# A change to a kernel

A Trainium2 kernel in raw Bass. Each change is traced through the code before it is run; then its result is given, and at the end why.

## The inputs

From the reference program:

~~~python
D_MODEL = 1024
BATCH = 1
SEQ = 1024
DEPTH = 1
D_MIX = D_MODEL
S5_WIDTH = D_MIX // 2
S5_GROUP = 16
S5_GROUPS = S5_WIDTH // S5_GROUP
S5_STATE = 64
S5_MAX_RE = -1e-4
DN_HEADS = 4
DN_HEAD_DIM = 128
DN_WIDTH = DN_HEADS * DN_HEAD_DIM
DN_CONV = 5
DN_CHUNK = 64
IN_COLS = S5_WIDTH + 4 * DN_WIDTH + 4 * DN_HEADS
N_EXPERT_GROUPS = 4
EXPERTS_PER_GROUP = 8
N_EXPERTS = N_EXPERT_GROUPS * EXPERTS_PER_GROUP
TOP_K = 2
D_EXPERT = 512
MOE_BLOCK = 128
NORM_EPS = 1e-6
kernel_name = 'hybrid_s5_gdn_hier_moe_encoder'
~~~

The reference program's inputs, by name, type and shape:

~~~text
x: float32 [1, 1024, 1024]
norm_mix: float32 [1, 1024]
w_in: float32 [1, 1024, 2576]
s5_lam_re: float32 [1, 2, 32, 64]
s5_lam_im: float32 [1, 2, 32, 64]
s5_log_dt: float32 [1, 2, 32]
s5_b_re: float32 [1, 2, 32, 64, 16]
s5_b_im: float32 [1, 2, 32, 64, 16]
s5_c_re: float32 [1, 2, 32, 16, 64]
s5_c_im: float32 [1, 2, 32, 16, 64]
s5_d: float32 [1, 512]
s5_w_glu: float32 [1, 512, 512]
s5_b_glu: float32 [1, 512]
gdn_conv_w: float32 [1, 5, 1536]
gdn_a_log: float32 [1, 2, 4]
gdn_dt_bias: float32 [1, 2, 4]
gdn_norm_w: float32 [1, 128]
w_out: float32 [1, 1024, 1024]
norm_ffn: float32 [1, 1024]
router_w_group: float32 [1, 1024, 4]
router_b_group: float32 [1, 4]
router_w_expert: float32 [1, 4, 1024, 8]
router_b_expert: float32 [1, 4, 8]
expert_w_gate: float32 [1, 32, 1024, 512]
expert_w_up: float32 [1, 32, 1024, 512]
expert_w_down: float32 [1, 32, 512, 1024]
norm_final: float32 [1024]
~~~

## The kernel

This version passes the check below. Parts that the changes do not touch are left out, as marked.

~~~python
from contextlib import ExitStack, contextmanager
import math
import concourse.bass as bass
from concourse import mybir
F32 = mybir.dt.float32
F32R = mybir.dt.float32r
I32 = mybir.dt.int32
U32 = mybir.dt.uint32
ALU = mybir.AluOpType
ACT = mybir.ActivationFunctionType
AX = mybir.AxisListType
P = 128
D = 1024
L = 1024
KT = D // P
TT = L // P
H = 4
# ... lines 18 to 20 left out
NG = 32
# ... lines 22 to 25 left out
NP5 = NG // 2
IN_COLS = 2576
EPS = 1e-6
NEXP = 32
# ... lines 30 to 36 left out
class Steps:
    def __init__(self, eng, sem):
        self.eng, self.sem, self.n = eng, sem, 0
    def __call__(self, ins):
        self.n += 1
        ins.then_inc(self.sem, 1)
        return self.n
    def done(self, n=None):
        self.eng.wait_ge(self.sem, self.n if n is None else n)
class Core:
# ... lines 47 to 49 left out
    def sb(self, name, shape, dt=F32, side="left"):
        return self.stack.enter_context(self.nc.sbuf_tensor(name, shape, dt, side=side))
    def ps(self, name, shape, dt=F32):
        return self.stack.enter_context(self.nc.psum_tensor(name, shape, dt))
    def sem(self, name):
        self.sems.append(self.nc.alloc_semaphore(name))
        return self.sems[-1]
# ... lines 57 to 60 left out
def constants(core):
    c = {}
    c["ident"] = core.sb("ident", [P, P])
    c["ones"] = core.sb("ones", [P, P])
# ... lines 65 to 77 stand in the diff
                            pattern=[[-1, P]], channel_multiplier=1))
    for i, lv in enumerate((4, 5)):
        s, n = 2 ** lv, P // 2 ** (lv + 1)
        for d in range(2):
            v = c["level"][d][:, i, :].rearrange("p (m a s) -> p m a s", m=n, a=2)
            step(pool.memset(c["level"][d][:, i, :], 0.0))
            step.done()
            half = v[:, :, d, :]
            ones = one.rearrange("p (m a s) -> p m a s", m=n, a=2)[:, :, 0, :]
            lo = s if d == 0 else 0
            step(pool.affine_select(out=half, in_=ones, compare_op=ALU.is_ge, fill=0.0, base=-lo,
                                    pattern=[[-2 * s, n], [0, s]], channel_multiplier=1))
            step.done()
            step(pool.affine_select(out=half, in_=half, compare_op=ALU.is_ge, fill=0.0, base=lo + s - 1,
                                    pattern=[[2 * s, n], [0, s]], channel_multiplier=-1))
            step.done()
    near = c["diag16"][:].rearrange("p (b j) -> p b j", j=16)
    step(pool.affine_select(out=near, in_=one.rearrange("p (b j) -> p b j", j=16), compare_op=ALU.is_ge, fill=0.0,
                            base=0, pattern=[[-16, 8], [0, 16]], channel_multiplier=1))
# ... lines 97 to 102 stand in the diff
    q_rows = core.sb("q_rows", [P, TT, DW])
    work = core.sb("conv_work", [P, 2 * (L + 4) + 2 * L])
    convin = work[:, 0:2 * (L + 4)].rearrange("p (a n) -> p a n", a=2)
    acc = work[:, 2 * (L + 4):].rearrange("p (a n) -> p a n", a=2)
    u_raw = work[:, 0:KT * S5W].rearrange("p (k n) -> p k n", k=KT)
    uS = work[:, 0:NG * T5 * GC].rearrange("p (g n) -> p g n", g=NG)
    act_t = core.sb("conv_silu", [P, L])
    z_rows = act_t[:].rearrange("p (a n) -> p a n", a=2)
    sq = core.sb("square", [P, 9 * P])
    factor = core.sb("block_factors", [P, 16, 16])
    along = core.sb("block_rows", [P, 4, 16])
# ... lines 114 to 120 stand in the diff
    ss = core.sb("x_ss", [P, TT])
    ms = core.sb("x_ms", [P, TT])
    rs = core.sb("x_rs", [P, TT])
    nss = core.sb("qk_ss", [P, 2, H, TT])
# ... lines 125 to 130 stand in the diff
    tr_ps = core.ps("turn_ps", [P, 2, 2, 512])
    bank = [tr_ps[:, n // 2, n % 2, :] for n in range(4)]
    names = ("made par_ld cw_ld x_sq x_ms x_rt x_h x_tr h_hi h_lo w_hi w_lo step z_eaten projected projected_out "
             "cw_turned cw_out first_half convolved silu turned rows_out squared summed qk_ss qk_rt scaled scaled_act back back_out "
# ... lines 135 to 146 stand in the diff
    ZH = ZC // 2
# ... lines 148 to 154 stand in the diff
    def piece(n):
        if n < KT - 1:
# ... lines 157 to 159 left out
        if n < CONV:
            k = n - KT
            return early[:, k * D:(k + 1) * D].rearrange("p (w n) -> p w n", w=2)
# ... lines 163 to 187 left out
    with nc.Block() as block:
        @block.sync
        def _(sp):
            def load_conv(j):
                if j < 2:
                    t5.stages_free(sp)
                else:
# ... lines 195 to 208 stand in the diff
                t5.store_E(sp, u)
            load_conv(0)
            load_conv(1)
            g.spill(sp)
            for t, d, ch, lane in first_steps:
                for i, src in enumerate((g_dram[d], g_dram[2])):
# ... lines 215 to 219 left out
            sp.wait_ge(made, 1)
# ... lines 221 to 240 left out
                sp.dma_start(x_dram[t, 1 - d, d], inv[lane:lane + 32, 0:256]).then_inc(S["x_st"], 16)
                sp.dma_start(x_dram[t, d, d], inv_t[lane:lane + 32, :]).then_inc(S["x_st"], 16)
# ... lines 243 to 252 stand in the diff
            pool.memset(inv, 0.0).then_inc(S["inv_made"], 1)
            pool.wait_ge(S["inv_made"], 1)
            pool.memset(inv.rearrange("p (a b) -> p a b", b=17)[:, :, 0:1], 1.0).then_inc(S["inv_made"], 1)
# ... lines 256 to 270 stand in the diff
                return pe.matmul(dst, left(1), right(0), start=False, stop=k == KT - 1)
# ... lines 272 to 277 stand in the diff
                    if t == 0:
                        pe.wait_ge(S["w_lo"], k + 1)
                    for half in range(2):
                        mm = three(mm_ps[:, t % 2, half, 0:ZH], lambda w: hT[w][:, k, t * P:(t + 1) * P],
                                   lambda w: piece(k)[:, w, half * ZH:half * ZH + ZH], k)
# ... lines 283 to 298 stand in the diff
                    if t == 0:
                        pe.wait_ge(S["w_lo"], KT + k + 1)
# ... lines 301 to 308 stand in the diff
            def turn(j):
                pe.wait_ge(S["silu"], j + 1)
                if j:
                    pe.wait_ge(S["rows_out"], j)
                for t in range(TT):
                    mm = pe.transpose(tr_ps[:, 0, t // 4, (t % 4) * P:(t % 4 + 1) * P],
                                      act_t[:, t * P:(t + 1) * P], c["ident"][:])
                if 4 <= j < 8:
                    mm = keys_by_keys(j - 4)
                mm.then_inc(S["turned"], 1)
# ... lines 319 to 346 left out
            for j in range(NJ):
# ... lines 348 to 369 left out
                if j >= 1:
                    turn(j - 1)
# ... lines 372 to 375 left out
            back(7)
# ... lines 377 to 391 stand in the diff
                    act.wait_ge(S["projected"], TT)
# ... lines 393 to 403 left out
            def z_out(t):
                act.wait_ge(S["projected"], t + 1)
                if t >= 2:
                    act.wait_ge(z_st[t % 2], 16 * (t // 2))
                act.activation(z_rows[:, t % 2, 0:ZH], mm_ps[:, t % 2, 0, 0:ZH], ACT.Silu)
                act.activation(z_rows[:, t % 2, ZH:], mm_ps[:, t % 2, 1, 0:DW - ZH], ACT.Silu)
                act.activation(out["ab"][:, t, :], mm_ps[:, t % 2, 1, DW - ZH:ZH], ACT.Copy
                               ).then_inc(S["projected_out"], 1)
                act.wait_ge(S["projected_out"], t + 1)
                act.dma_start(z_dram[t], z_rows[:, t % 2, :]).then_inc(z_st[t % 2], 16)
            def u_out(t):
                act.wait_ge(S["projected"], TT + t + 1)
# ... lines 416 to 444 stand in the diff
            z_out(5)
            t5.twiddle(act, 1)
            z_out(6)
# ... lines 448 to 463 stand in the diff
            g.factors(act)
# ... lines 465 to 467 left out
            u_out(6)
            u_out(7)
            for m in range(NG // 4):
                t5.u_out(act, m)
# ... lines 472 to 512 left out
            for j in range(NJ - 1):
# ... lines 514 to 548 left out
                if j in (4, 8):
                    w = j // 4 - 1
                    act.wait_ge(S["qk_ss"], w + 1)
                    act.activation(nrt[:, w], nss[:, w], ACT.Sqrt).then_inc(S["qk_rt"], 1)
                if j == 9:
                    act.wait_ge(S["n_sq"], 1)
                    act.activation(along[:, 3, :], along[:, 2, :], ACT.Sqrt).then_inc(S["n_rt"], 1)
# ... lines 556 to 572 left out
                               tr_ps[:, 0, half].rearrange("p (t n) -> p t n", n=P), ACT.Copy
                               ).then_inc(S["rows_out"], 1)
# ... lines 575 to 583 stand in the diff
                                             in1=hT[0][:, k, dst].bitcast(F32), op0=ALU.mult, op1=ALU.subtract
                                             ).then_inc(S["h_lo"], 1)
            def lo_weights(n):
                dve.wait_ge(S["w_hi"], n + 1)
                dve.tensor_tensor(piece(n)[:, 1], raw_piece(n), piece(n)[:, 0].bitcast(F32), ALU.subtract
                                  ).then_inc(S["w_lo"], 1)
            for half in range(2):
                ts = slice(4 * half, 4 * half + 4)
                dve.wait_ge(S["x_sq"], 4 * half + 4)
                dve.tensor_scalar(ms[:, ts], ss[:, ts], 1.0 / D, EPS, ALU.mult, ALU.add).then_inc(S["x_ms"], 1)
                dve.wait_ge(S["x_rt"], half + 1)
# ... lines 595 to 617 stand in the diff
            t5.make_E(dve, 2)
            t5.make_E(dve, 3)
# ... lines 620 to 623 left out
            lo_weights(CONV)
            lo_weights(CONV + 1)
# ... lines 626 to 631 left out
            dve.wait_ge(S["cw_out"], 1)
# ... lines 633 to 636 left out
            for j in range(NJ - 1):
# ... lines 638 to 705 left out
                if j == 10:
                    blocks.join(dve, base)
                    blocks.turn(dve, inv_t).then_inc(S["based"], 1)
# ... lines 709 to 724 left out
        return Core(nc, s).sb(name, shape, dt, side=side)
# ... lines 726 to 735 left out
def fill_expert_rows(sp, c, y_dram, filled, part, parts):
    n = L * 2 // P
    rows = y_dram[n * P:, :].rearrange("(b p) (r c) -> p b r c", p=P, c=P)
    for b in range(part, rows.shape[1], parts):
        ones = c["ones"][:].rearrange("p (r c) -> p r c", r=1).broadcast_to([P, D // P, P])
        sp.dma_start(rows[:, b], ones).then_inc(filled, 16)
class gates:
    def __init__(self, core, c, a, out, tb, bank, g_dram):
        self.c, self.a, self.tb, self.bank, self.g_dram = c, a, tb, bank, g_dram
        self.gT = core.sb("gate_sums_turned", [8 * TT, 3, P])
        self.rows_out = core.sem("gate_rows_out")
# ... lines 747 to 750 left out
        self.ld, self.v, self.s, self.m = (core.sem("gate_" + n) for n in ("ld", "dve", "act", "pe"))
        self.xa, self.xb = out["ab"][:, :, 0:8], out["ab"][:, :, 8:16]
    def sync(self, sp):
        for i, name in enumerate(("gdn_dt_bias", "gdn_a_log")):
            sp.dma_start(self.par[:, i, :], self.a[name].rearrange("o d h -> o (d h)").partition_broadcast(P)
                         ).then_inc(self.ld, 16)
    def begin(self, dve):
        self.step = Steps(dve, self.v)
        dve.wait_ge(self.ld, 32)
# ... lines 760 to 762 left out
        t1, par, step = self.t1, self.par, self.step
# ... lines 764 to 768 left out
        step(dve.scalar_tensor_tensor(out=self.tb["g"][:], in0=t1[:], scalar=-1.0,
                                      in1=par[:, 1:2, :].broadcast_to([P, TT, 8]),
                                      op0=ALU.mult, op1=ALU.mult))
    def totals(self, dve):
        tb, step, bank = self.tb, self.step, self.bank
# ... lines 774 to 805 left out
    def sums(self, pe):
# ... lines 807 to 817 left out
        pe.transpose(self.bank[0:8 * TT, 3 * P:4 * P], self.tb["beta"][:].rearrange("p t h -> p (t h)"),
                     self.c["ident"][:]).then_inc(self.m, 1)
# ... lines 820 to 844 left out
class block_inverses:
# ... lines 846 to 878 left out
    def turn(self, dve, turned):
        return dve.tensor_copy(turned.rearrange("p (r c) -> p r c", c=16), self.x16.rearrange("p c r -> p r c"))
def delta_net(nc, core, c, a, out, tb, o_sum, a_dram, x_dram, g_dram, s5_dram, x1, tab_ld):
# ... lines 882 to 894 left out
    half = core.sb("blocks_half", [NB, 64])
# ... lines 896 to 901 left out
    S = {n: [core.sem(f"dn_{n}{d}") for d in range(2)] for n in names}
    gb_ld = [[core.sem(f"dn_gb_ld{d}{s}") for s in range(2)] for d in range(2)]
    based, base_step, x_out = core.sem("dn_based"), core.sem("dn_base_step"), core.sem("dn_x_out")
# ... lines 905 to 924 left out
    with nc.Block() as block:
# ... lines 926 to 1068 left out
        def _(dve):
# ... lines 1070 to 1074 left out
            def invert_blocks(t):
# ... lines 1076 to 1082 left out
                blocks.turn(dve, inv_t[:]).then_inc(based, 1)
# ... lines 1084 to 1253 left out
def s5_cooked(flat):
    parts, at = {}, 0
    for name, n in COOKED:
        parts[name] = flat[:, at:at + n]
        at += n
    for name in ("B", "C"):
        parts[name] = parts[name].rearrange("p (i j q) -> p i j q", i=2, q=GC)
    parts["pw"] = parts["pw"].rearrange("p (i k j) -> p i k j", i=2, k=T5 + 1)
    parts["npi"] = parts["npi"].rearrange("p (k j) -> p k j", k=T5 + 1)
    return parts
class s5_discretised:
    def __init__(self, core, c, a, space, results, rho, banks):
        DJ = 2 * NP5
        self.c, self.a, self.banks, self.rho = c, a, banks, rho
# ... lines 1268 to 1275 left out
        self.Cn = BC[:, 2 * DJ * GC:].rearrange("p (i n) -> p i n", i=8)
        self.raw = take(3 * P)[0:DJ].rearrange("p (i n) -> p i n", i=3)
        self.ldt = take(2)[0:DJ]
        self.lam = take(3 * DJ).rearrange("p (i n) -> p i n", i=3)
        self.s = take(17 * DJ).rearrange("p (i n) -> p i n", i=17)
        self.cooked = results[:, 0:COOKED_COLS]
        self.tmp = results[:, COOKED_COLS:COOKED_COLS + DJ * GC]
        self.ld, self.v, self.acts, self.m, self.ev = (
            core.sem("s5d_" + n) for n in ("ld", "dve", "act", "pe", "c_out"))
        self.made = {n: core.sem("s5d_made_" + n) for n in ("ar", "theta", "cooked")}
    N_LD = 2 + 1 + 2 + 16
    RE, DTC, AR, TH, TN, EM, EE, SN, SH, DR, DI, MM, T1, T2, QR, QI, TAU = range(17)
    def loads(self, eng):
        a, ld = self.a, self.ld
        for i, n in enumerate(("s5_lam_re", "s5_lam_im")):
            eng.dma_start(self.raw[:, i, :], a[n][0].rearrange("d (j a) n -> (d j) (a n)", a=2)).then_inc(ld, 16)
        eng.dma_start(self.ldt, a["s5_log_dt"][0].rearrange("d (j a) -> (d j) a", a=2)).then_inc(ld, 16)
        for i, n in enumerate(("s5_b_re", "s5_b_im")):
            eng.dma_start(self.B[:, i], a[n][0].rearrange("d (j a) n q -> (a n) (d j) q", a=2)).then_inc(ld, 16)
        for i, n in enumerate(("s5_c_re", "s5_c_im")):
            for d in range(2):
                for half in range(2):
                    src = a[n][0, d].rearrange("(h j a) p n -> h a j p n", h=2, a=2)[half]
# ... lines 1299 to 1318 stand in the diff
            act.activation(s[:, self.DTC], lam[:, 2], ACT.Exp).then_inc(self.acts, 1)
        elif part == 1:
            act.wait_ge(self.made["ar"], 1)
            act.activation(s[:, self.TN], s[:, self.AR], ACT.Tanh, scale=0.5).then_inc(self.acts, 1)
        elif part == 2:
            act.wait_ge(self.made["theta"], 1)
            act.activation(s[:, self.SN], s[:, self.TH], ACT.Sin).then_inc(self.acts, 1)
# ... lines 1326 to 1332 stand in the diff
                act.activation(C[:, ri, dj:dj + 8, :], self.banks[1 + i // 4][:, (i % 4) * P:(i % 4 + 1) * P]
                               .rearrange("p (j q) -> p j q", q=GC), ACT.Copy).then_inc(self.ev, 1)
    def first(self, dve):
        self.step = Steps(dve, self.v)
        dve.wait_ge(self.ld, 16 * self.N_LD)
# ... lines 1338 to 1344 stand in the diff
        def ew(dst, x, y, op, mark=None, n=1):
            step.done()
            if mark is None:
                step(TTo(dst, x, y, op))
            else:
                TTo(dst, x, y, op).then_inc(made[mark], 1)
                dve.wait_ge(made[mark], n)
        dve.wait_ge(self.acts, 2)
        step(dve.tensor_scalar(s[:, RE], lam[:, 0], -1e-4, None, ALU.min))
        ew(s[:, AR], s[:, RE], s[:, DTC], ALU.mult, "ar")
# ... lines 1355 to 1360 left out
        step(STT(out=s[:, TH], in0=s[:, T1], scalar=-6.28125, in1=s[:, TH], op0=ALU.mult, op1=ALU.add))
        step.done()
        step(STT(out=s[:, TH], in0=s[:, T1], scalar=-(TWO_PI - 6.28125), in1=s[:, TH],
                 op0=ALU.mult, op1=ALU.add))
        step.done()
        dve.tensor_scalar(s[:, TH], s[:, TH], 3.141592, -3.141592, ALU.min, ALU.max).then_inc(made["theta"], 1)
        dve.wait_ge(made["theta"], 1)
# ... lines 1368 to 1371 left out
        dve.wait_ge(self.acts, 3)
# ... lines 1373 to 1377 left out
        step(STT(out=s[:, EM], in0=s[:, TN], scalar=2.0, in1=s[:, T2], op0=ALU.mult, op1=ALU.mult))
        step.done()
        step(dve.tensor_scalar(s[:, EE], s[:, EM], 1.0, None, ALU.add))
        dve.wait_ge(self.acts, 5)
        step.done()
        step(STT(out=s[:, T1], in0=s[:, SH], scalar=-2.0, in1=s[:, SH], op0=ALU.mult, op1=ALU.mult))
# ... lines 1384 to 1393 left out
        ew(s[:, T1], s[:, DR], s[:, RE], ALU.mult)
        ew(s[:, T2], s[:, DI], lam[:, 1], ALU.mult)
        ew(s[:, T1], s[:, T1], s[:, T2], ALU.add)
        ew(s[:, QR], s[:, T1], s[:, MM], ALU.mult)
        ew(s[:, T1], s[:, DI], s[:, RE], ALU.mult)
        ew(s[:, T2], s[:, DR], lam[:, 1], ALU.mult)
        ew(s[:, T1], s[:, T1], s[:, T2], ALU.subtract)
        ew(s[:, QI], s[:, T1], s[:, MM], ALU.mult)
# ... lines 1402 to 1407 stand in the diff
        step(dve.tensor_copy(out["pw"][:, 1, 1, :], s[:, DI]))
        tmp = self.tmp[:, 0:4 * DJ].rearrange("p (k n) -> p k n", k=4)
        for w in (1, 2, 4):
            xr = out["pw"][:, 0, w:w + 1, :].broadcast_to([P, w, DJ])
            xi = out["pw"][:, 1, w:w + 1, :].broadcast_to([P, w, DJ])
            yr, yi = out["pw"][:, 0, 1:w + 1, :], out["pw"][:, 1, 1:w + 1, :]
            zr, zi = out["pw"][:, 0, w + 1:2 * w + 1, :], out["pw"][:, 1, w + 1:2 * w + 1, :]
            ew(zr, xr, yr, ALU.mult)
            ew(tmp[:, 0:w], xi, yi, ALU.mult)
            ew(zr, zr, tmp[:, 0:w], ALU.subtract)
# ... lines 1418 to 1431 left out
        dve.tensor_scalar(out["npi"], out["pw"][:, 1], -1.0, None, ALU.mult).then_inc(made["cooked"], 1)
# ... lines 1433 to 1443 left out
class s5_tables:
    HJ = NP5 // 2
    def __init__(self, core, c, a, s5, q_rows, kv, signed, stages, tmp, tr_ps, dram):
        self.core, self.c, self.a, self.s5, self.dram = core, c, a, s5, dram
# ... lines 1448 to 1450 left out
        self.banks = [tr_ps[:, n // 2, n % 2, :] for n in range(4)]
# ... lines 1452 to 1465 left out
        self.S = {n: core.sem("s5t_" + n) for n in names}
        self.turned, self.turned_out, self.kernel_out = (self.S[n] for n in ("turned", "turned_out", "kernel_out"))
        self.a_st, self.g_st = ([core.sem(f"s5t_{n}{i}") for i in range(2)] for n in ("angles_out", "G_out"))
        self.e_st = [core.sem(f"s5t_E_out{i}") for i in range(len(self.stage))]
        self.u_st = [core.sem(f"s5t_u_out{i}") for i in range(2)]
# ... lines 1471 to 1487 left out
    def powers(self, d, hf, ri, n, reverse):
        x = self.k5["npi"][:, 0:n, self.js(d, hf)] if ri == 2 else self.k5["pw"][:, ri, 0:n, self.js(d, hf)]
        if reverse:
            x = x[:, ::-1, :]
        return x.rearrange("p k (j o) -> p j k o", o=1).broadcast_to([P, self.HJ, n, GC])
# ... lines 1493 to 1495 left out
    def loads(self, pool):
        pool.dma_start(self.Dc[:], self.a["s5_d"][0].rearrange("(j r) -> r j", r=P)).then_inc(self.S["ld"], 16)
# ... lines 1498 to 1502 left out
        S = self.S
# ... lines 1504 to 1534 left out
    def turn_E(self, pe, u):
        S = self.S
        pe.wait_ge(S["E_made"], u + 1)
        if u:
            pe.wait_ge(S["turned_out"], 4 * u)
        for b in range(4):
            for x in range(4):
                j, ri = 2 * b + x // 2, x % 2
                mm = pe.transpose(self.banks[b][:, x * P:(x + 1) * P],
                                  self.e_pair(u)[ri][:, j * P:(j + 1) * P], self.c["ident"][:])
            mm.then_inc(S["turned"], 1)
# ... lines 1546 to 1552 left out
        S = self.S
# ... lines 1554 to 1566 left out
    def E_out(self, act, u):
        S = self.S
        for n in range(4 * u, 4 * u + 4):
            slot, turn = n % len(self.stage), n // len(self.stage)
            act.wait_ge(S["turned"], n + 1)
            if turn:
                act.wait_ge(self.e_st[slot], 16 * turn)
            act.activation(self.stage[slot], self.banks[n % 4], ACT.Copy).then_inc(S["turned_out"], 1)
    def u_out(self, act, m):
        S = self.S
        act.wait_ge(S["turned"], 17 + m)
        act.activation(self.q_rows[:, 512 * m:512 * m + 512], self.banks[m % 4], ACT.Copy).then_inc(S["turned_out"], 1)
# ... lines 1579 to 1589 left out
        dst = self.dram[8 * half:8 * half + 8, :, S5_U:S5_COLS]
# ... lines 1591 to 1596 left out
    def twiddle(self, act, u):
        S = self.S
        sn, cs = self.a_pair(u)
        act.wait_ge(S["angles"], u + 1)
# ... lines 1601 to 1606 left out
        S = self.S
# ... lines 1608 to 1626 left out
        S = self.S
        self.step = step = Steps(dve, S["v"])
        step(dve.memset(self.half_pi[:], math.pi / 2))
        step(dve.tensor_reduce(self.dm[:], self.c["ident"][:].rearrange("p (g q) -> p q g", q=GC), AX.X, ALU.add))
    def after(self, dve, dst, x, y, op, mark=None):
# ... lines 1632 to 1653 left out
    def angles(self, dve, u):
        S = self.S
        d, hf = self.unit(u)
        if u == 0:
            dve.wait_ge(S["ramped"], 1)
            dve.wait_ge(self.s5.m, 2)
        elif u >= 2:
            dve.wait_ge(self.a_st[u % 2], 48 * (u // 2))
        sn, cs = (x.rearrange("p (j n) -> p j n", n=NC5) for x in self.a_pair(u))
        tau = self.k5["tau"][:, self.js(d, hf)].rearrange("p (j o) -> p j o", o=1).broadcast_to([P, self.HJ, NC5])
        rmp = self.ramp[:].rearrange("p (o n) -> p o n", o=1).broadcast_to([P, self.HJ, NC5])
        self.after(dve, sn, tau, rmp, ALU.mult)
        self.step.done()
        self.step(dve.tensor_scalar(cs, sn, MAGIC, MAGIC, ALU.add, ALU.subtract))
        self.after(dve, sn, sn, cs, ALU.subtract, "angles")
    def make_BD(self, dve, u):
        S = self.S
# ... lines 1671 to 1680 left out
        S = self.S
# ... lines 1682 to 1702 left out
    def skip(self, dve):
        step, S = self.step, self.S
        dve.wait_ge(S["ld"], 16)
# ... lines 1706 to 1710 left out
        S, KK = self.S, self.KK[hf]
# ... lines 1712 to 1727 left out
def s5_and_projection(nc, core, c, a, s5_dram, ring, tab_ld, rho, yT, x1, wo, wo_hi, wo_lo, o_sum, z_dram, ydn,
# ... lines 1729 to 1731 left out
    with ExitStack() as s:
        free = Core(nc, s)
        hT = free.sb("h_turned", [P, KT, P])
        sq, nf = free.sb("op_square", [P, D]), free.sb("norm_ffn", [P, D])
# ... lines 1736 to 1749 left out
    ss = core.sb("gn_ss", [P, TT, H])
# ... lines 1751 to 1766 left out
    mm_ps = tps[:].rearrange("p (s a) n -> p s a n", s=2)
# ... lines 1768 to 1770 left out
    S = {n: core.sem("s5m_" + n) for n in names}
# ... lines 1772 to 1774 left out
    Q = {n: core.sem("op_" + n) for n in names}
    store = [Q["store0"], Q["store1"]]
    z_ld = [core.sem(f"s5m_z_ld{n}") for n in range(4)]
# ... lines 1778 to 1791 left out
    with nc.Block() as block:
        @block.sync
        def _(sp):
            for j in range(S5_EARLY, S5_RING):
                load_s5_row(sp, tab_ld, ring, s5_dram, j)
            with nc.allow_non_contiguous_dma(reason="small parameters"):
                sp.dma_start(bg[:], a["s5_b_glu"][0].rearrange("(k p) -> p k", p=P)).then_inc(S["ld"], 16)
                sp.dma_start(nw[:], a["gdn_norm_w"].rearrange("o n -> n o")).then_inc(S["nw_ld"], 16)
            sp.dma_start(wg[:], a["s5_w_glu"][0].rearrange("(k p) n -> p k n", p=P)).then_inc(S["ld"], 16)
# ... lines 1801 to 1806 left out
            sp.wait_ge(S["ymm"], NP5)
# ... lines 1808 to 1810 left out
            sp.dma_start(x1[:], a["x"].rearrange("b (t p) d -> p (b t) d", p=P)).then_inc(Q["x_ld"], 16)
# ... lines 1812 to 1824 left out
            sp.dma_start(w_first[:], a["expert_w_gate"][0, 0].rearrange("(p k) n -> p k n", k=KT)
                         ).then_inc(Q["first"], 16)
# ... lines 1827 to 1832 left out
            sp.wait_ge(Q["first"], 16)
        @block.tensor
        def _(pe):
# ... lines 1836 to 1925 left out
            def rank(n):
                tiles = RANKED[n]
                dst, first, end = pos_ps[:, 0:NEXP * len(tiles)], tiles[0], tiles[-1] + 1
                pe.wait_ge(Q["both"], end)
# ... lines 1930 to 1932 left out
            def count():
                pe.wait_ge(Q["summed"], TT + 1)
                pe.wait_ge(Q["read"], len(RANKED))
                pe.matmul(cnt_ps, c["ones"][:], r["sum"][:, TT], start=True, stop=True).then_inc(Q["counted"], 1)
# ... lines 1937 to 1951 left out
            pe.wait_ge(S["yout"], NP5 // 2)
            pe.wait_ge(S["ld"], 32)
# ... lines 1954 to 1998 left out
        def _(dve):
# ... lines 2000 to 2029 left out
            dve.tensor_scalar(ss[:], ss[:], 1.0 / DH, EPS, ALU.mult, ALU.add).then_inc(S["means"], 1)
# ... lines 2031 to 2085 left out
                    picks(dve.tensor_scalar(r["one"][:, t, k], r["down"][:], place, None, ALU.is_equal))
                    picks.done()
                    if k == 0:
                        picks(dve.scalar_tensor_tensor(out=em, in0=r["one"][:, t, 0], scalar=-3.0 * BIG, in1=em,
                                                       op0=ALU.mult, op1=ALU.add))
# ... lines 2091 to 2094 left out
                dve.sem_inc(Q["both"], 1)
# ... lines 2096 to 2101 left out
            def place(t):
                n, one = t % 2, r["one"][:, t]
# ... lines 2104 to 2128 left out
            dve.wait_ge(Q["x_ld"], 16)
            for t in range(TT):
                if t == 1:
                    dve.wait_ge(Q["made"], ROUTE_MADE)
# ... lines 2133 to 2141 left out
                dve.wait_ge(Q["sq"], t + 1)
                dve.tensor_scalar(stats["ms"][:, t:t + 1], stats["ss"][:, t:t + 1], 1.0 / D, EPS, ALU.mult, ALU.add
                                  ).then_inc(Q["ms"], 1)
# ... lines 2145 to 2196 left out
        def _(act):
# ... lines 2198 to 2232 left out
            for j in range(NP5):
                if j >= 2:
                    act.wait_ge(S["scan"], j - 1)
                for d in range(2):
                    act.activation(decay[:, j % 2, d], starts[:], ACT.Copy,
                                   scale=rho[:, NP5 * d + j:NP5 * d + j + 1]).then_inc(S["decay"], 1)
# ... lines 2239 to 2246 left out
            act.activation(rt[:], ss[:], ACT.Sqrt).then_inc(S["roots"], 1)
# ... lines 2248 to 2257 left out
            act.wait_ge(S["ymm"], NP5)
# ... lines 2259 to 2261 left out
            act.wait_ge(S["ld"], 32)
# ... lines 2263 to 2279 left out
            for t in range(TT):
# ... lines 2281 to 2283 left out
                if t:
                    act.wait_ge(Q["sq"], t)
                act.activation(sq[:], x1[:, t, :], ACT.Square, accum_out=stats["ss"][:, t:t + 1]).then_inc(Q["sq"], 1)
                act.wait_ge(Q["ms"], t + 1)
                act.activation(stats["rt"][:, t:t + 1], stats["ms"][:, t:t + 1], ACT.Sqrt).then_inc(Q["rt"], 1)
# ... lines 2289 to 2328 left out
        "one": core.sb("r_one", [P, TT, 2, NEXP]),
        "both": core.sb("r_both", [P, TT, NEXP]),
        "cell": core.sb("r_cell", [P, 2, 2, TABLE], F32R),
    }
def make_route(pool, c, r, kept, made, summed):
    loose = {"allow_small_or_imprecise_dtypes": True}
    pool.iota(kept["iota"][:], [[1, P]], base=0, channel_multiplier=0, **loose).then_inc(made, 1)
    pool.iota(r["token"][:], [[P, TT]], base=0, channel_multiplier=1, **loose).then_inc(made, 1)
    pool.iota(r["down"][:], [[-1, NEXP]], base=NEXP, channel_multiplier=0, **loose).then_inc(made, 1)
    pool.iota(kept["bound"][:], [[P, LEVELS + 1]], base=0, channel_multiplier=0, **loose).then_inc(made, 1)
    pool.affine_select(out=r["strict"][:], in_=c["ones"][:], compare_op=ALU.is_gt, fill=0.0, base=0,
                       pattern=[[1, P]], channel_multiplier=-1).then_inc(made, 1)
    pool.memset(r["sum"][:, 0], 0.0).then_inc(summed, 1)
def experts(nc, core, c, a, kept, w_first, h_dram, y_dram, x1, out):
# ... lines 2343 to 2380 left out
    S = {n: core.sem("ex_" + n) for n in names}
    ld = [core.sem(f"ex_ld{j}") for j in range(6)]
    gathered = [core.sem(f"ex_gathered{s}") for s in range(2)]
    stored = [core.sem(f"ex_stored{s}") for s in range(2)]
# ... lines 2385 to 2399 left out
    RES = 7
    ON_POOL = TT - 2
    res = at_end[:, 0:RES * D].rearrange("p (s n) -> p s n", s=RES)
    sq, nf = at_end[:, RES * D:], core.sb("norm_final_w", [P, D])
    got = [[core.sem(f"ex_got{t}{k}") for k in range(2)] for t in range(TT)]
    out_stored = [core.sem(f"ex_out_stored{t}") for t in range(TT)]
# ... lines 2406 to 2414 left out
        w, half = ((wg, wu, wd)[j // 2], j % 2)
# ... lines 2416 to 2429 left out
    with nc.Block() as block:
        @block.sync
        def _(sp):
            def expert(b):
                return sp.value_load(rt["block"][0:1, bass.ds(b, 1)], min_val=0, max_val=NEXP - 1)
            def load(j, e):
# ... lines 2436 to 2438 left out
                sp.dma_start(raw(j), w[:, bass.ds(e, 1), half * n:half * n + n, :].rearrange("p o k n -> p (o k) n")
                             ).then_inc(ld[j], 16)
# ... lines 2441 to 2474 left out
                pool.sem_inc(S["turn"], 1)
# ... lines 2476 to 2478 left out
            step = Steps(pool, S["small"])
# ... lines 2480 to 2518 left out
            pool.sem_inc(S["turn"], 1)
# ... lines 2520 to 2535 left out
            pool.sem_inc(S["turn"], 1)
# ... lines 2537 to 2540 left out
            pool.sem_inc(S["turn"], 1)
# ... lines 2542 to 2791 left out
                dve.tensor_tensor_scan(reach[:, NEXP:], c["ones"][:, 0:1].broadcast_to([P, TABLE - NEXP]), more[:].rearrange("p e j -> p (e j)"), float(NEXP),
                                       ALU.mult, ALU.add).then_inc(S["reach"], 1)
# ... lines 2794 to 2923 left out
        core = Core(nc, whole)
# ... lines 2925 to 2980 left out
~~~

## The check

Each version is built for the chip and then run in the instruction-level simulator with its race detector on. The run must end, and the outputs must be finite and agree with the reference within bounds. A version can fail by a data race, a semaphore race, a deadlock, NaN or inf, wrong values, a read of memory that it has not written, or a refusal by the build. The simulator fills memory that was never written with NaN and refuses most reads of bytes that still belong to an earlier tile. The race detector takes semaphore waits and drains, with what follows from them, as order. Queue order serves between TensorE's matmuls and transposes, except in the row-tile case below; on another engine it does not order a compute instruction's write after an earlier compute instruction's read, whatever the distance. It also counts as data races, when nothing orders them, two engines on one PSUM bank and 32-partition quadrant, reads included; two matmuls from different row tiles of one tiling mode into one bank and quadrant; and two Pool instructions in which different Q7 cores both read or both write the same 16 partitions, the cores being counted from each operand's start partition. A wait on an engine's compute instruction covers its earlier compute instructions. Most reads of SBUF or PSUM bytes last written under another tensor's name are refused, padding included.

## Change 1, to the kernel above

~~~diff
--- before.py
+++ after.py
@@ -65,13 +65,14 @@
     c["pair"] = core.sb("upto_pair", [P, 2 * P])
     c["upto"] = [c["pair"][:, 0:P], c["pair"][:, P:2 * P]]
     return c
-def make_constants(pool, c, made):
-    step = Steps(pool, made)
+def make_identity(pool, c, step):
     step(pool.memset(c["ones"][:], 1.0))
     step.done()
     one = c["ones"][:]
     step(pool.affine_select(out=c["ident"][:], in_=one, compare_op=ALU.is_equal, fill=0.0, base=0,
                             pattern=[[1, P]], channel_multiplier=-1))
+def make_constants(pool, c, step):
+    one = c["ones"][:]
     step(pool.affine_select(out=c["upto"][0][:], in_=one, compare_op=ALU.is_ge, fill=0.0, base=0,
                             pattern=[[1, P]], channel_multiplier=-1))
     step(pool.affine_select(out=c["upto"][1][:], in_=one, compare_op=ALU.is_ge, fill=0.0, base=0,
@@ -97,6 +98,7 @@
     step.done()
     step(pool.affine_select(out=near, in_=near, compare_op=ALU.is_ge, fill=0.0, base=15,
                             pattern=[[16, 8], [0, 16]], channel_multiplier=-1))
+X_LOADS = ((0, 1), (1, 2), (2, 4), (4, 6), (6, 8))
 def in_projection(nc, core, c, a, out, tb, y_dram, filled, s5_dram, g_dram, z_dram, a_dram, x_dram):
     kv, qT, kT, rho = (out[n] for n in ("kv", "qT", "kT", "rho"))
     hT = [core.sb(f"hT_{w}", [P, KT, L], F32R) for w in ("hi", "lo")]
@@ -114,7 +116,13 @@
     raw = core.sb("w_raw", [P, 2 * KT * P])
     signed = scratch(nc, "s5_signed_sines", [P, 2 * KT * P])
     split = core.sb("w_split", [P, 2, 2, KT * P], F32R)
-    xs = out["x_rows"]
+    x_first, x_second = out["x_rows"][:, 0:4], work[:, 0:4 * D].rearrange("p (t n) -> p t n", t=4)
+    def x_tiles(first, end):
+        if first < 4:
+            return x_first[:, first:end]
+        return x_second[:, first - 4:end - 4]
+    def x_tile(t):
+        return x_tiles(t, t + 1)[:, 0]
     rows = [q_rows, kv[:, 0:TT], kv[:, TT:2 * TT]]
     early = out["w_pieces"][:]
     split_flat = split[:].rearrange("p s w n -> p (s w n)")
@@ -125,6 +133,7 @@
     nrt = core.sb("qk_rt", [P, 2, H, TT])
     nrs = core.sb("qk_rs", [P, 2, H, TT])
     normw = core.sb("norm_mix_w", [P, KT])
+    first_root = core.sb("x_first_root", [P, 1])
     cw_rows = core.sb("conv_w_rows", [60, P])
     cw = core.sb("conv_w", [P, 5, 12])
     mm_ps = core.ps("proj_ps", [P, 2, 2, 512])
@@ -135,12 +144,13 @@
              "kk_out kk_st blk_ld k_rs along_ld f_diff f_exp n_sq n_rt n_inv inv_made base based x_st").split()
     S = {n: core.sem("pj_" + n) for n in names}
     made = S["made"]
-    x_ld = [core.sem(f"pj_x_ld{i}") for i in range(4)]
+    x_ld = [core.sem(f"pj_x_ld{i}") for i in range(len(X_LOADS))]
     z_ld = [core.sem(f"pj_z_ld{i}") for i in range(KT)]
     u_ld = [core.sem(f"pj_u_ld{i}") for i in range(4)]
     cv_ld = [core.sem(f"pj_conv_w_ld{i}") for i in range(2)]
     z_st = [core.sem(f"pj_z_stored{i}") for i in range(2)]
     x_rows = a["x"].rearrange("b (t p) d -> p (b t) d", p=P)
+    loaded_with = {t: i for i, (first, end) in enumerate(X_LOADS) for t in range(first, end)}
     w_in = a["w_in"][0].rearrange("(k p) n -> p k n", p=P)
     NJ = 12
     ZC = 528
@@ -148,7 +158,7 @@
     CONV = 2 * KT
     g = gates(core, c, a, out, tb, bank[3], g_dram)
     s5 = s5_discretised(core, c, a, qT[:].rearrange("p h n -> p (h n)"), kT[:].rearrange("p h n -> p (h n)"), rho,
-                        bank[0:3])
+                        [bank[3][:, 64:512], mm_ps[:, 1, 0, :], mm_ps[:, 1, 1, :]])
     q_flat = q_rows[:].rearrange("p t n -> p (t n)")
     t5 = s5_tables(core, c, a, s5, q_flat, kv[:].rearrange("p a n -> p (a n)"), signed[:],
                    [raw[:, 512 * n:512 * n + 512] for n in range(4)], sq[:], tr_ps, s5_dram)
@@ -195,14 +205,13 @@
                     sp.wait_ge(S["w_lo"], CONV + j - 1)
                 sp.dma_start(raw_piece(CONV + j).rearrange("p (k n) -> p k n", k=KT),
                              w_in[:, :, 512 + P * j:512 + P * (j + 1)]).then_inc(cv_ld[j % 2], 16)
-            for i in range(4):
-                sp.dma_start(xs[:, 2 * i:2 * i + 2], x_rows[:, 2 * i:2 * i + 2]).then_inc(x_ld[i], 16)
-            with nc.allow_non_contiguous_dma(reason="small parameters"):
-                sp.dma_start(normw[:], a["norm_mix"][0].rearrange("(k p) -> p k", p=P)).then_inc(S["par_ld"], 16)
+            for i, (first, end) in enumerate(X_LOADS):
+                sp.dma_start(x_tiles(first, end), x_rows[:, first:end]).then_inc(x_ld[i], 16)
             for k in range(KT):
                 sp.dma_start(raw_piece(k), w_in[:, k, 2048:2048 + ZC]).then_inc(z_ld[k], 16)
             sp.dma_start(cw_rows[:], a["gdn_conv_w"][0].rearrange("j (t p) -> (j t) p", p=P)).then_inc(S["cw_ld"], 16)
             g.sync(sp)
+            sp.wait_ge(S["x_tr"], 2 * KT)
             for i in range(4):
                 sp.dma_start(u_raw[:, 2 * i:2 * i + 2, :], w_in[:, 2 * i:2 * i + 2, 0:S5W]).then_inc(u_ld[i], 16)
             for u in range(4):
@@ -243,10 +252,12 @@
             sp.wait_ge(S["x_st"], 128)
         @block.gpsimd
         def _(pool):
-            make_constants(pool, c, made)
+            constant_step = Steps(pool, made)
+            make_identity(pool, c, constant_step)
             with nc.allow_non_contiguous_dma(reason="small parameters"):
                 s5.loads(pool)
                 t5.loads(pool)
+            make_constants(pool, c, constant_step)
             t5.clear(pool)
             t5.store(pool)
             pool.wait_ge(S["summed"], 8)
@@ -256,15 +267,25 @@
         @block.tensor
         def _(pe):
             pe.wait_ge(made, 2)
-            for n in range(2 * KT):
+            def turn_x(n):
                 half, k = n // KT, n % KT
                 pe.wait_ge(S["x_h"], 4 * half + 4)
-                if n >= 4:
+                if n == 11:
+                    pe.wait_ge(S["cw_out"], 1)
+                    pe.wait_ge(s5.acts, 1)
+                elif n >= 4:
                     pe.wait_ge(S["h_lo"], n - 3)
                 for t in range(4):
                     mm = pe.transpose(bank[n % 4][:, t * P:(t + 1) * P],
-                                      xs[:, 4 * half + t, k * P:(k + 1) * P], c["ident"][:])
+                                      x_tile(4 * half + t)[:, k * P:(k + 1) * P], c["ident"][:])
                 mm.then_inc(S["x_tr"], 1)
+            for n in range(11):
+                turn_x(n)
+            s5.turn_C(pe)
+            pe.wait_ge(S["h_lo"], KT)
+            pe.wait_ge(S["cw_ld"], 16)
+            pe.transpose(bank[3][:, 0:60], cw_rows[:], c["ident"][0:60, 0:60]).then_inc(S["cw_turned"], 1)
+            s5.turn_lam(pe)
             def three(dst, left, right, k):
                 pe.matmul(dst, left(0), right(0), start=k == 0, stop=False)
                 pe.matmul(dst, left(0), right(1), start=False, stop=False)
@@ -272,6 +293,8 @@
             for t in range(TT):
                 if t % 4 == 0:
                     pe.wait_ge(S["h_lo"], KT + 2 * t)
+                if t == 1:
+                    pe.wait_ge(s5.ev, 8)
                 if t >= 2:
                     pe.wait_ge(S["projected_out"], t - 1)
                 for k in range(KT):
@@ -283,16 +306,13 @@
                     if t == TT - 1 and k < KT - 1:
                         mm.then_inc(S["z_eaten"], 1)
                 mm.then_inc(S["projected"], 1)
-                if t == 0:
-                    pe.wait_ge(S["h_lo"], 2 * KT)
-                    pe.wait_ge(S["cw_ld"], 16)
-                    pe.transpose(bank[3][:, 0:60], cw_rows[:], c["ident"][0:60, 0:60]).then_inc(S["cw_turned"], 1)
-                    s5.turn(pe)
-                if t == 6:
-                    pe.wait_ge(S["cw_out"], 1)
-                    pe.wait_ge(s5.ev, 8)
+                if t == 1:
+                    for n in range(11, 2 * KT - 1):
+                        turn_x(n)
+                elif t == 2:
+                    turn_x(2 * KT - 1)
+                elif t == 6:
                     t5.turn_E(pe, 0)
-            t5.turn_E(pe, 1)
             for t in range(T5):
                 pe.wait_ge(S["projected_out"], TT + t - 1)
                 for k in range(KT):
@@ -301,8 +321,8 @@
                     mm = three(mm_ps[:, t % 2, 0, :], lambda w: hT[w][:, k, t:L:T5],
                                lambda w: piece(KT + k)[:, w, :], k)
                 mm.then_inc(S["projected"], 1)
-                if t in (2, 4):
-                    t5.turn_E(pe, t // 2 + 1)
+                if t in (1, 3, 4):
+                    t5.turn_E(pe, (1, 3, 4).index(t) + 1)
                 if t == 5:
                     pe.wait_ge(t5.turned_out, 16)
                     g.sums(pe)
@@ -377,15 +397,15 @@
             turn_half(1)
         @block.scalar
         def _(act):
-            def hi_rows(half):
-                for n in range(KT * half, KT * half + KT):
-                    k = n % KT
+            def hi_rows(first, end):
+                for n in range(first, end):
+                    half, k = n // KT, n % KT
                     act.wait_ge(S["x_tr"], n + 1)
                     act.activation(hT[0][:, k, half * 512:half * 512 + 512], bank[n % 4], ACT.Copy,
                                    scale=normw[:, k:k + 1]).then_inc(S["h_hi"], 1)
             def hi_weights(n):
                 if n < KT:
-                    act.wait_ge(S["x_tr"], KT if n < 3 else 2 * KT)
+                    act.wait_ge(S["x_tr"], KT)
                 elif n < 2 * KT - 1:
                     act.wait_ge(S["z_eaten"], n - KT + 1)
                 elif n == 2 * KT - 1:
@@ -416,29 +436,34 @@
                 act.activation(uS[:, :, t * GC:(t + 1) * GC],
                                mm_ps[:, t % 2, 0, :].rearrange("p (g q) -> p g q", q=GC), ACT.Copy
                                ).then_inc(S["projected_out"], 1)
+            with nc.allow_non_contiguous_dma(reason="small parameters"):
+                act.dma_start(normw[:], a["norm_mix"][0].rearrange("(k p) -> p k", p=P)).then_inc(S["par_ld"], 16)
+            act.wait_ge(made, 1)
+            act.activation(first_root[:], c["ones"][:, 0:1], ACT.Sqrt)
             for t in range(TT):
-                act.wait_ge(x_ld[t // 2], 16)
+                act.wait_ge(x_ld[loaded_with[t]], 16)
                 if t:
                     act.wait_ge(S["x_sq"], t)
-                act.activation(sq[:, 0:D], xs[:, t, :], ACT.Square, accum_out=ss[:, t:t + 1]).then_inc(S["x_sq"], 1)
+                act.activation(sq[:, 0:D], x_tile(t), ACT.Square, accum_out=ss[:, t:t + 1]).then_inc(S["x_sq"], 1)
                 if t % 4 == 3:
                     act.wait_ge(S["x_ms"], 2 * (t // 4) + 1)
                     act.activation(rs[:, t - 3:t + 1], ms[:, t - 3:t + 1], ACT.Sqrt).then_inc(S["x_rt"], 1)
             act.wait_ge(S["par_ld"], 16)
-            hi_rows(0)
-            for n in range(3):
+            hi_rows(0, KT)
+            for n in range(4):
                 hi_weights(n)
-            hi_rows(1)
-            for n in range(3, KT):
+            s5.act_part(act, 3)
+            for n in range(4, KT):
                 hi_weights(n)
-            z_out(0)
+            hi_rows(KT, 11)
             act.wait_ge(S["cw_turned"], 1)
             act.activation(cw[:].rearrange("p a n -> p (a n)"), bank[3][:, 0:60], ACT.Copy).then_inc(S["cw_out"], 1)
             s5.act_part(act, 0)
             s5.act_part(act, 1)
             s5.act_part(act, 2)
+            z_out(0)
             z_out(1)
-            s5.act_part(act, 3)
+            hi_rows(11, 2 * KT)
             for t in range(2, 5):
                 z_out(t)
             t5.twiddle(act, 0)
@@ -448,16 +473,16 @@
             t5.E_out(act, 0)
             for n in range(KT, CONV):
                 hi_weights(n)
-            t5.E_out(act, 1)
             z_out(7)
             u_out(0)
+            u_out(1)
+            t5.E_out(act, 1)
             t5.twiddle(act, 2)
-            u_out(1)
+            u_out(2)
             t5.twiddle(act, 3)
-            u_out(2)
+            u_out(3)
             t5.E_out(act, 2)
             g.softplus(act)
-            u_out(3)
             u_out(4)
             t5.E_out(act, 3)
             u_out(5)
@@ -575,9 +600,9 @@
         @block.vector
         def _(dve):
             step = Steps(dve, S["step"])
-            def lo_rows(half):
-                for n in range(KT * half, KT * half + KT):
-                    k = n % KT
+            def lo_rows(first, end):
+                for n in range(first, end):
+                    half, k = n // KT, n % KT
                     dve.wait_ge(S["h_hi"], n + 1)
                     dst = slice(half * 512, half * 512 + 512)
                     dve.scalar_tensor_tensor(out=hT[1][:, k, dst], in0=bank[n % 4], scalar=normw[:, k:k + 1],
@@ -595,23 +620,23 @@
                 dve.reciprocal(ms[:, ts], rs[:, ts]).then_inc(S["x_ms"], 1)
                 dve.wait_ge(S["x_ms"], 2 * half + 2)
                 for t in range(4 * half, 4 * half + 4):
-                    dve.tensor_scalar(xs[:, t, :], xs[:, t, :], ms[:, t:t + 1], None, ALU.mult).then_inc(S["x_h"], 1)
-            lo_rows(0)
-            for n in range(3):
+                    dve.tensor_scalar(x_tile(t), x_tile(t), ms[:, t:t + 1], None, ALU.mult).then_inc(S["x_h"], 1)
+            lo_rows(0, KT)
+            s5.first(dve)
+            for n in range(KT):
                 lo_weights(n)
-            lo_rows(1)
-            for n in range(3, KT):
-                lo_weights(n)
-            s5.first(dve)
+            lo_rows(KT, 11)
             s5.factors(dve)
+            lo_rows(11, 2 * KT)
+            s5.powers(dve)
             t5.begin(dve)
             t5.angles(dve, 0)
             t5.angles(dve, 1)
             t5.make_E(dve, 0)
             t5.make_E(dve, 1)
-            t5.angles(dve, 2)
             for n in range(KT, CONV):
                 lo_weights(n)
+            t5.angles(dve, 2)
             t5.angles(dve, 3)
             dve.wait_ge(S["projected_out"], TT)
             g.begin(dve)
@@ -1299,20 +1324,22 @@
                     for x in range(2):
                         dst = self.Cn[:, 4 * i + 2 * d + half, NS * x:NS * x + NS]
                         eng.dma_start(dst, src[x]).then_inc(ld, 16)
-    def turn(self, pe):
+    def turn_C(self, pe):
+        pe.wait_ge(self.ld, 16 * self.N_LD)
+        for i in range(8):
+            mm = pe.transpose(self.banks[1 + i // 4][:, (i % 4) * P:(i % 4 + 1) * P], self.Cn[:, i, :],
+                              self.c["ident"][:])
+        mm.then_inc(self.m, 1)
+    def turn_lam(self, pe):
         DJ, ident = 2 * NP5, self.c["ident"]
-        pe.wait_ge(self.ld, 16 * self.N_LD)
         pe.wait_ge(self.v, 1)
         for i in range(3):
             mm = pe.transpose(self.banks[0][:, i * DJ:(i + 1) * DJ], self.raw[:, i, :], ident[0:DJ, 0:DJ])
         mm.then_inc(self.m, 1)
-        for i in range(8):
-            mm = pe.transpose(self.banks[1 + i // 4][:, (i % 4) * P:(i % 4 + 1) * P], self.Cn[:, i, :], ident[:])
-        mm.then_inc(self.m, 1)
     def act_part(self, act, part):
         s, lam, DJ = self.s, self.lam, 2 * NP5
         if part == 0:
-            act.wait_ge(self.m, 1)
+            act.wait_ge(self.m, 2)
             act.activation(lam.rearrange("p i n -> p (i n)"), self.banks[0][:, 0:3 * DJ], ACT.Copy
                            ).then_inc(self.acts, 1)
             act.wait_ge(self.acts, 1)
@@ -1326,7 +1353,7 @@
             act.activation(s[:, self.SH], s[:, self.TH], ACT.Sin, scale=0.5).then_inc(self.acts, 1)
         elif part == 3:
             C = s5_cooked(self.cooked)["C"]
-            act.wait_ge(self.m, 2)
+            act.wait_ge(self.m, 1)
             for i in range(8):
                 ri, d, half = i // 4, (i // 2) % 2, i % 2
                 dj = NP5 * d + 8 * half
@@ -1338,7 +1365,7 @@
         self.step(dve.tensor_copy(self.raw[:, 2, :].rearrange("p (a n) -> p a n", a=2),
                                   self.ldt.rearrange("p (a o) -> p a o", o=1).broadcast_to([2 * NP5, 2, NS])))
     def factors(self, dve):
-        DJ, s, lam, step, made = 2 * NP5, self.s, self.lam, self.step, self.made
+        s, lam, step, made = self.s, self.lam, self.step, self.made
         RE, DTC, AR, TH, TN, EM, EE, SN, SH, DR, DI, MM, T1, T2, QR, QI, TAU = range(17)
         out = s5_cooked(self.cooked)
         TTo, STT = dve.tensor_tensor, dve.scalar_tensor_tensor
@@ -1402,6 +1429,13 @@
         ew(self.rho[:], s[:, EE], s[:, EE], ALU.mult)
         ew(self.rho[:], self.rho[:], self.rho[:], ALU.mult)
         ew(self.rho[:], self.rho[:], self.rho[:], ALU.mult)
+    def powers(self, dve):
+        DJ, s, step, made = 2 * NP5, self.s, self.step, self.made
+        DR, DI, QR, QI = self.DR, self.DI, self.QR, self.QI
+        out = s5_cooked(self.cooked)
+        def ew(dst, x, y, op):
+            step.done()
+            step(dve.tensor_tensor(dst, x, y, op))
         step(dve.memset(out["pw"][:, 0, 0, :], 1.0))
         step(dve.memset(out["pw"][:, 1, 0, :], 0.0))
         step(dve.tensor_scalar(out["pw"][:, 0, 1, :], s[:, DR], 1.0, None, ALU.add))
~~~

### Trace

1. The hunks, in order.
 - Constants: `make_constants` is split into `make_identity` and a remainder that shares one `Steps(pool, made)`.
 - `X_LOADS`: five loads, semaphores `x_ld[0..4]`. Tiles 0-3 lie in `out["x_rows"]`, tiles 4-7 in `work[:, 0:4096]`.
 - `first_root` [P, 1] is new.
 - `s5.banks` becomes `[bank[3][:, 64:512], mm_ps[:, 1, 0, :], mm_ps[:, 1, 1, :]]`. It was `bank[0:3]`.
 - sync: the u loads wait for `x_tr` 16. The `normw` load moves to the scalar queue.
 - gpsimd: the loads are issued between the two constant functions.
 - tensor: `turn_x` 0..10, `turn_C`, the conv-weight transpose, `turn_lam`, then z tiles with `turn_x` 11..15 among them. The calls of `turn_E` 1 and 2 move.
 - scalar: `hi_rows`/`hi_weights`, `act_part`, `z_out` and `E_out` are reordered, and a warm-up Sqrt is added.
 - vector: `lo_rows` is split at 11, `s5.first` is earlier, and `powers` is split from `factors`.
 - s5: `turn` is split, and the `m` thresholds 1 and 2 change places.

2. Constants. `made` reaches 1 for `ones` and 2 for `ident`, as before. `make_constants` reads `ones`, which the `step.done()` inside `make_identity` already covers. The warm-up Sqrt waits `made` 1, reads `ones[:, 0:1]` and writes only `first_root`. Closed.

3. x placement. `work` has 2*1028 + 2048 = 4104 columns, so 4096 fit. `loaded_with` gives 0, 1, 2, 2, 3, 3, 4, 4, and each wait of 16 belongs to one DMA. Does `u_raw` (columns 0..4095) overwrite x tiles 4-7 too early? `sp.wait_ge(S["x_tr"], 2 * KT)` places those loads after the last transpose has read them. Squares and scalings precede through `x_sq` and `x_h`. Closed.

4. `hi_weights(n)` for n < 8 now waits `x_tr` 8 only. The lines of `piece` for n < KT - 1 are left out. If they alias `x_rows`, its used half (tiles 0-3) is read by turns 0..7, and `x_tr` 8 covers exactly those. The second half no longer holds x. Nothing printed contradicts this.

5. Does the `turn_x` interleave deadlock? Turns 8..10 wait `x_h` 8 and `h_lo` 5..7, all from `lo_rows(0, KT)`. Turn 11, after z tile 1, waits `cw_out` 1 and `s5.acts` 1. Scalar reaches both after `hi_rows(KT, 11)`, without needing any `projected`. Turns 12..14 wait `h_lo` 9..11, given by `lo_rows(KT, 11)`. Turn 15 comes after z tile 2 and waits `h_lo` 12. That needs `hi_rows` n = 11, which stands behind `z_out(1)` and so `projected` 2, already posted. z tile 2 needs `projected_out` 1, from `z_out(0)`. z tile 4 waits `h_lo` 16. Vector runs `lo_rows(11, 16)` after `factors`, which needs `acts` up to 5 from parts 0-2, and these stand before `z_out(0)`. No cycle.

6. u part. turn_E 1, 2, 3 follow u tiles 1, 3, 4. Tile 1 needs `projected_out` 8, from `z_out(7)`; `E_out(1)` stands after `u_out(1)`. Tile 3 needs 10, and `E_out(2)` stands after `u_out(3)`. Tile 4 needs 11, and `E_out(3)` stands after `u_out(4)`. The counts fit. u loads need `x_tr` 16, reached after z tile 2, with no dependence on anything sync issues behind that wait. Closed.

7. `turn_C` writes `mm_ps` slot 1 and posts `m` 1. `act_part(3)` waits `m` 1, reads both banks and posts `ev` 8. z tile 1, the first to write slot 1, waits `ev` 8. Tile 0 uses slot 0. The `ld` wait stands in `turn_C`, ahead of `turn_lam` in the same stream. Closed. `turn_lam` posts `m` 2, and `act_part(0)` and `angles` wait 2. Closed.

8. Bank 3. The sequence on TensorE is:
 - turn 7 writes bank 3, and `h_lo` 8 covers its readers;
 - `pe.transpose(bank[3][:, 0:60], cw_rows[:], ...).then_inc(S["cw_turned"], 1)`;
 - `s5.turn_lam(pe)`: `pe.wait_ge(self.v, 1)`, then three transposes into `self.banks[0][:, i * DJ:(i + 1) * DJ]`, now bank 3 columns 64..159.
 
 On ScalarE: `act.wait_ge(S["cw_turned"], 1)`, then `act.activation(cw..., bank[3][:, 0:60], ACT.Copy).then_inc(S["cw_out"], 1)`.
 Is the scalar read ordered against the three transposes? The columns differ, but both accesses touch all 128 partitions of one bank. The Trainium skill's PSUM page says that disjoint columns of one bank and quadrant still collide between two engines, and that the guard must be by bank and quadrant.

9. Possible orders for that pair.
 - Read before transposes: TensorE would need a wait that follows from `cw_out`. The first `cw_out` wait is in `turn_x(11)`, after z tile 1, long after `turn_lam`. The wait on `v` 1 is met by `s5.first` on VectorE, after `lo_rows(0, KT)`. `first` waits on the DMA loads, and the printed part shows nothing tied to `cw_out`. VectorE up to there waits on `h_hi` 8, which scalar posts well before the conv-weight copy.
 - Transposes before read: scalar waits only `cw_turned` 1, posted by the transpose before `turn_lam`. Its `m` 1 wait in `act_part(3)` is met by `turn_C`, earlier still. `m` 2 is awaited only in `act_part(0)`, after the copy.
 
 Neither direction is ordered. Before the change the lambda turns went to bank 0 and the conv weights to bank 3, so the pair lay in different banks.

10. Other bank 3 accesses: the scalar read of columns 64..159 waits `m` 2. `turn_x(11)` waits `cw_out` 1 and `acts` 1, so it follows both scalar reads. `turn_E(0)` follows through `E_made`, which VectorE posts after `lo_rows(11, 16)`. These close. Only the conv-weight copy is exposed.

11. Values. `powers` repeats the removed lines with the same `Steps` count and the same slots (`DR`, `DI`, `QR`, `QI`). The order of dependent steps is kept, and the transposed data is the same. No wrong value shows.

12. Weighing. No deadlock and no unwritten read shows in the printed lines. The one fault is TensorE writing bank 3 in `turn_lam` while ScalarE may read bank 3 for `cw`. The missing order does not depend on the schedule, and the checker counts such a bank pair as a data race. The forecast is a data race there.

Verdict before the run: it fails with a data race (chance of passing: 7 in 100).

### Result

The version failed with a data race.

~~~text
PsumBankConflict: PSUM bank conflict (core 0): Activation READ(turn_ps) and the earlier PE WRITE(turn_ps) both use PSUM bank 7, partitions 0-31, and nothing orders them: the earlier instruction is PE instruction #56 and engine Activation is only synchronized with PE instructions through #53.
Prior Instruction I-532 :  PE Matmult out=[dt.float32@turn_ps_set+1664:[[2048, 128], [1, 32]]] in=[dt.float32@ident_set:[[128, 32], [1, 32]], dt.float32@qT_set+2304:[[4096, 32], [1, 128]]] start_tensor_calc=True stop_tensor_calc=True is_transpose=True tile_size=(32, 128) tile_position=(0, 0)  update:S[s5d_pe]++1
Current Instruction I-2285 : ACT Activation wait:S[pj_cw_turned]>=1 out=[dt.float32@conv_w_set:[[60, 128], [1, 60]]] in=[dt.float32@turn_ps_set+1536:[[2048, 128], [1, 60]], 0, 1, 0] func=ActivationFunctionType.Copy  update:S[pj_cw_out]++1
~~~

## Trying a fix

Steps 8 and 9 found it. PE #53 is the `cw_rows` transpose; #56, at +1664 (column 128 of `bank[3]`), is `turn_lam`'s third; I-2285 is the `cw` copy. Waiting `m` 2 before that copy orders all three writes first, and `act_part(0)` waits for that count next anyway.

~~~diff
--- before.py
+++ after.py
@@ -458,4 +458,5 @@
             hi_rows(KT, 11)
             act.wait_ge(S["cw_turned"], 1)
+            act.wait_ge(s5.m, 2)
             act.activation(cw[:].rearrange("p a n -> p (a n)"), bank[3][:, 0:60], ACT.Copy).then_inc(S["cw_out"], 1)
             s5.act_part(act, 0)
~~~

`m` 2 is posted by the last lambda transpose, so the copy follows every write of `turn_lam`; the next write to bank 3, `turn_x(11)`, already waits for `cw_out` 1. No cycle: `turn_lam` needs the loads, `h_lo` 8 and `v` 1, none of which needs `cw_out`. The new risk is small. The remaining risk is a second fault in the reordered streams or left-out lines, since the run stopped early. Chance of passing: 80 in 100.

The patched version passed the check.

The run confirms that the wait on `m` 2 removes the reported conflict and that no further fault or deadlock shows in the simulator; the patched version was not run on a chip. It cures the fault by ordering the two accesses. It gives up the chance for the `cw` copy to run before or beside the lambda transposes. No other printed place needs the same mend.

## Why change 1 failed

Disjoint columns do not separate two engines: the PSUM page of the Trainium skill and the stated check both go by bank and quadrant. Before the change the lambda turns wrote bank 0, so waiting only for `cw_turned` was safe.

A chip is exposed too (not run): the skill measured TensorE writes against ScalarE reads in one bank and quadrant as `PSUM_COLLISION` when the streams overlap in time, and a colliding reader mostly gets wrong data.

The trace in hindsight. Step 8 found the shared bank and step 9 decided it by testing both directions; both hold. Two wordings are wrong. Step 5 takes `x_h` 8 from `lo_rows(0, KT)`, but the scalings before it post `x_h`, and only `h_lo` 5..7 come from `lo_rows`. Step 11 speaks of removed lines, but the diff keeps them in place under the new `powers`. Step 4 rests on the left-out lines of `piece`. The patched version keeps every changed line and adds one wait, so for the simulator its pass settles that doubt and the absence of a deadlock in steps 5 and 6.

To carry over. When a change moves an engine's access, a read or a write, into another PSUM bank, unused columns of it included, list each other engine's accesses to that bank and quadrant and find what orders each pair: a wait or a drain, or what follows from them.
